# A change to a kernel

A Trainium2 kernel in Tile. Each change is traced through the code before it is run; then its result is given, and at the end why.

## The inputs

From the reference program:

~~~python
D_MODEL = 1024
BATCH = 1
SEQ = 256
DEPTH = 2
CTX_LEN = 256
GRID_W = 64
EPS = 1e-6
N_MOD = 6
HEAD_DIM = 64
ATTN_WIDTH = D_MODEL // 2
N_HEADS = ATTN_WIDTH // HEAD_DIM
N_KV_HEADS = 2
Q_PER_KV = N_HEADS // N_KV_HEADS
ROPE_THETA = 10000.0
ATTN_BLOCK = 128
SSD_WIDTH = D_MODEL - ATTN_WIDTH
SSD_HEAD_DIM = 64
SSD_HEADS = SSD_WIDTH // SSD_HEAD_DIM
SSD_GROUPS = 2
HEADS_PER_GROUP = SSD_HEADS // SSD_GROUPS
D_STATE = 128
CONV_WIDTH = 5
SSD_CHUNK = 128
D_FF = -(-8 * D_MODEL // (3 * 256)) * 256
Q_DIM = N_HEADS * HEAD_DIM
KV_DIM = N_KV_HEADS * HEAD_DIM
BC_DIM = SSD_GROUPS * D_STATE
XBC_DIM = SSD_WIDTH + 2 * BC_DIM
IN_DIM = Q_DIM + 2 * KV_DIM + SSD_WIDTH + XBC_DIM + SSD_HEADS
IN_SPLITS = (Q_DIM, Q_DIM + KV_DIM, Q_DIM + 2 * KV_DIM, Q_DIM + 2 * KV_DIM + SSD_WIDTH,
             Q_DIM + 2 * KV_DIM + SSD_WIDTH + XBC_DIM)
N_HEADS_2 = D_MODEL // HEAD_DIM
N_KV_HEADS_2 = 4
GROUP = N_HEADS_2 // N_KV_HEADS_2
RMS_EPS = 1e-6
NEG_INF = -1e30
def setup_inputs(seed=0):
    out = dict(first_inputs(seed))
    for name, value in second_inputs(seed + 1).items():
        if name != "x":
            out[name + "_2"] = value
    return out
def setup_inputs(seed=0):
    import zlib
    import numpy as np
    out = dict(_drawn_inputs(seed))
    spreads = {}
    factors = {'q_norm': 8.0,
     'k_norm': 8.0,
     'conv_b': 3.399,
     'd_skip': 2.742,
     'attn_gain_2': 3.714,
     'b_ada_2': 3.697,
     'kv_gain_2': 8.0,
     'b_kv_ada_2': 8.0,
     'cmp_pe_k_2': 5.642}
    for name, (base, spread) in spreads.items():
        noise = np.random.default_rng([zlib.crc32(name.encode()), seed]).standard_normal(out[name].shape)
        drawn = base * np.exp(spread * noise) if base else spread * noise
        out[name] = jnp.asarray(drawn.astype(out[name].dtype))
    for name, factor in factors.items():
        out[name] = (out[name] * factor).astype(out[name].dtype)
    return out
~~~

## The kernel

This version passes the check below. Parts that the changes do not touch are left out, as marked.

~~~python
import inspect
from contextlib import ExitStack, contextmanager
import numpy as np
import concourse.bass as bass
import concourse.tile as tile
from concourse import mybir
from concourse._compat import with_exitstack
F32 = mybir.dt.float32
F32R = mybir.dt.float32r
BF16 = mybir.dt.bfloat16
I32 = mybir.dt.int32
AF = mybir.ActivationFunctionType
ALU = mybir.AluOpType
AX = mybir.AxisListType
D = 1024
# ... lines 16 to 25 left out
C_ID, C_UF, C_UB, C_MF, C_MB = 0, 128, 256, 384, 512
# ... lines 27 to 43 left out
def shape_constants():
# ... lines 45 to 53 left out
    for t in range(2):
        tok = t * 128 + p
        ang = np.concatenate([(tok // 64)[:, None].astype(np.float32) * freqs,
                              (tok % 64)[:, None].astype(np.float32) * freqs], axis=1).astype(np.float64)
# ... lines 58 to 74 left out
class Prog:
# ... lines 76 to 99 left out
    def wk(self, *shape):
        n = int(np.prod(shape))
        t = self.wkp.tile([128, 520], F32, name="wk")[:, :n]
        if len(shape) == 1:
            return t
        names = "abc"[:len(shape)]
        return t.rearrange(f"p ({' '.join(names)}) -> p {' '.join(names)}", **dict(zip(names, shape)))
# ... lines 107 to 153 left out
    def setup(self):
# ... lines 155 to 158 left out
        self.ident = cons[:, C_ID:C_ID + 128]
        self.identr = self.cp.tile([128, 128], F32R, name="identr")
        nc.scalar.copy(self.identr, self.ident)
        self.ones = self.cp.tile([128, 128], F32, name="ones")
        nc.vector.memset(self.ones, 1.0)
# ... lines 164 to 171 left out
        for g in range(4):
            rows = self.wk(128)
            n = min(128, VEC_N - g * 128)
            nc.scalar.dma_start(rows[:n], a["vec"][g * 128:g * 128 + n])
            nc.tensor.transpose(pt[:, g * 128:g * 128 + n], rows[:n], self.ident[:n, :n])
# ... lines 177 to 192 left out
        for st, j, name in ((self.st1, 0, "c"), (self.st1, 1, "c_ctx"), (self.st2, 0, "c_2")):
            x = self.column(name)
            th = self.sm.tile([128, 8], F32, name="th")
            nc.scalar.activation(th, x, AF.Tanh, scale=0.5)
            nc.vector.tensor_scalar(th, th, 0.5, 0.5, op0=ALU.mult, op1=ALU.add)
# ... lines 198 to 216 left out
    def matvec_pe(self, w, c0, st, nd, dest, bname, boff):
# ... lines 218 to 229 left out
        for b in range(4):
            nc.tensor.transpose(pt[:, b * 128:b * 128 + 128], sb[:, b * 128:b * 128 + 128], self.ident)
# ... lines 232 to 238 left out
    def matvec_dve(self, w, c0, st, nd, dest, bname, boff):
        nc = self.nc
        accs = [self.mvp.tile([128, UNIT], F32, name="mv", bufs=4) for _ in range(2)]
        for hf in range(3 - nd):
            for k in range(KD):
                raw = self.matvec_unit(w, c0 + hf * UNIT, k)
                for cnd in range(nd):
                    acc = accs[hf + cnd]
                    with self.tc.issue_after(self.hold.ins) if self.hold else ExitStack():
                        if k == 0:
                            nc.vector.tensor_scalar(acc, raw, st[:, k, cnd:cnd + 1], None, op0=ALU.mult)
                        else:
                            nc.vector.scalar_tensor_tensor(acc, raw, st[:, k, cnd:cnd + 1], acc, op0=ALU.mult, op1=ALU.add)
                yield
        bank = self.bank("tr", 2)
        for g in range(4):
            nc.tensor.matmul(bank[32 * g:32 * g + 32, :], self.ones[:, 0:32], accs[g // 2][:, (g % 2) * 512:(g % 2) * 512 + 512],
# ... lines 256 to 259 left out
        for b in range(4):
            nc.tensor.transpose(pt[:, b * 128:b * 128 + 128], sb[:, b * 128:b * 128 + 128], self.ident)
# ... lines 262 to 268 left out
    def row_bcast(self, dst, col8):
        nc = self.nc
        for hf in range(2):
            b = self.bank()
            for k in range(4):
                kk = hf * 4 + k
                nc.tensor.matmul(b[:, k * 128:(k + 1) * 128], col8[:, kk:kk + 1].to_broadcast([128, 128]),
                                 self.ident, start=True, stop=True)
            self.evac(dst[:, hf * 512:hf * 512 + 512], b)
    def in_turn(self, name, op, after=None):
# ... lines 279 to 296 left out
    def unit(self, view, a, b, raw=None, after=None):
# ... lines 298 to 301 left out
        with self.tc.high_priority():
# ... lines 303 to 309 left out
            self.in_turn("hi", lambda: nc.scalar.copy(hl[:, 0], raw), after and after[0])
# ... lines 311 to 333 left out
    def rstd(self, ss, n, inv_n):
        nc = self.nc
        v, y, t = (self.small(name, n) for name in ("rs_v", "rs_y", "rs_t"))
        nc.vector.tensor_scalar(v, ss, inv_n, EPS, op0=ALU.mult, op1=ALU.add)
        nc.vector.tensor_scalar(t.bitcast(I32), v.bitcast(I32), 1, None, op0=ALU.logical_shift_right)
        nc.vector.tensor_scalar(y.bitcast(I32), t.bitcast(I32), -1.0, float(0x5F3759DF), op0=ALU.mult, op1=ALU.add)
        for _ in range(3):
            nc.vector.scalar_tensor_tensor(t, y, -0.5, y, op0=ALU.mult, op1=ALU.mult)
            nc.vector.tensor_mul(t, t, v)
            nc.vector.scalar_tensor_tensor(y, t, 1.5, y, op0=ALU.add, op1=ALU.mult)
# ... lines 344 to 348 left out
    def split_evac(self, hi, lo, src, scale=None, bias=None, keep=None):
# ... lines 350 to 354 left out
        if scale is None:
            nc.vector.tensor_copy(t, src)
        elif bias is None:
            nc.vector.tensor_scalar(t, src, scale, None, op0=ALU.mult)
        else:
            nc.vector.tensor_scalar(t, src, scale, bias, op0=ALU.mult, op1=ALU.add)
        nc.scalar.copy(hi, t)
        nc.vector.tensor_sub(lo, t, hi)
    def rs32(self, ss):
        v, r = self.sm.tile([128, 1], F32, name="rs_s", bufs=4), self.sm.tile([128, 1], F32, name="rs_r", bufs=4)
        self.nc.vector.scalar_tensor_tensor(v, ss[:, 0:1], D * EPS, ss[:, 1:2], op0=ALU.add, op1=ALU.add)
# ... lines 366 to 374 left out
    def prenorm(self, xs, dests):
# ... lines 376 to 380 left out
        for k0 in range(0, KD, per):
# ... lines 382 to 387 left out
            for A, sh, hT, col in dests:
                t = self.wk(per, n)
                for k in range(per):
                    kk = k0 + k
                    src = pt[:, k * n:k * n + n]
                    if k0 // per % 2:
                        nc.scalar.activation(t[:, k], src, AF.Identity, bias=sh[:, kk:kk + 1], scale=A[:, kk:kk + 1])
                    else:
                        nc.vector.tensor_scalar(t[:, k], src, A[:, kk:kk + 1], sh[:, kk:kk + 1], op0=ALU.mult, op1=ALU.add)
                hi, lo = (hT[:, i, k0:k0 + per, col:col + n] for i in range(2))
                nc.scalar.copy(hi, t)
                nc.vector.tensor_sub(lo, t, hi)
    def diagonal(self, x, r=None):
        d = self.sm.tile([128, 128], F32, name="diag", bufs=3)
        self.mark = self.nc.vector.tensor_scalar(d, self.ident, self.rs32(self.ssx[id(x)]) if r is None else r, 32.0,
                                                 op0=ALU.mult, op1=ALU.mult)
        return d
    def settle_pair(self, xs, srcs, row, post, w0):
# ... lines 406 to 410 left out
        def update(t, h):
            x = half(xs[t], h)
            if post:
                nc.vector.scalar_tensor_tensor(x, m[t, h], r[t], x, op0=ALU.mult, op1=ALU.add)
# ... lines 415 to 449 left out
    def settle(self, x, src, row, post):
# ... lines 451 to 460 left out
        if post:
            r = self.rs32(ss)
            for t, h in zip(m, self.halves(x)):
                nc.vector.scalar_tensor_tensor(h, t, r, h, op0=ALU.mult, op1=ALU.add)
# ... lines 465 to 471 left out
    def affine(self, w, sc):
        t = self.tiny("affine", 8)
        self.nc.vector.scalar_tensor_tensor(t, sc, 1.0, w, op0=ALU.add, op1=ALU.mult)
        return t
    def rope_tabs(self, dst, cos, sin, w=None, scale=1.0):
        nc = self.nc
        for h in range(2):
            nc.vector.tensor_scalar(dst[:, 0, h * 32:h * 32 + 32], cos, scale, None, op0=ALU.mult)
        nc.vector.tensor_scalar(dst[:, 1, 0:32], sin, -scale, None, op0=ALU.mult)
        nc.vector.tensor_scalar(dst[:, 1, 32:64], sin, scale, None, op0=ALU.mult)
# ... lines 482 to 485 left out
    def rope(self, dst, src, H, tab, out=None):
        nc = self.nc
        t2 = self.wk(8, 64)[:, :H]
        for h in range(2):
            nc.vector.tensor_mul(t2[:, :, h * 32:h * 32 + 32], src[:, :, 32 - h * 32:64 - h * 32],
                                 tab[:, 1, h * 32:h * 32 + 32].unsqueeze(1).to_broadcast([128, H, 32]))
        nc.vector.tensor_mul(dst, src, tab[:, 0].unsqueeze(1).to_broadcast([128, H, 64]))
# ... lines 493 to 495 left out
    def put_keys(self, pool, kS, d, H, t):
        nc = self.nc
        st = pool.tile([128, 2, H, 2, 64], F32R, name="kst")
        d2 = d.unsqueeze(2).to_broadcast([128, H, 2, 64])
        nc.scalar.copy(st[:, 0], d2)
        nc.vector.tensor_sub(st[:, 1], d2, st[:, 0])
        st = st.bitcast(F32)
        sl = slice(t * 128, t * 128 + 128)
        for i, copy in enumerate((nc.scalar.copy, nc.vector.tensor_copy)):
            p = self.bank("tr", 2)
            for h in range(H):
                nc.tensor.transpose(p[:, h * 128:h * 128 + 128], st[:, i, h].rearrange("p a d -> p (a d)"), self.ident)
            copy(kS[i][:, :, sl], p[:, :H * 128].rearrange("p (h n) -> p h n", h=H))
    def query_stack(self, pool, d, H):
        nc = self.nc
        qS = pool.tile([128, 8, 128], F32R, name="qS", bufs=2)[:, :H]
        for g in range(0, H, 4):
# ... lines 513 to 517 left out
            for h in range(4):
                nc.tensor.transpose(pt[:, h * 128:h * 128 + 128], st[:, h].rearrange("p a d -> p (a d)"), self.ident)
# ... lines 520 to 530 left out
    def attention_group(self, g, hb, nk, nkt, q_of, k_of, v_of, mask, o_of, sums):
        nc = self.nc
        st = {}
        def scores():
            sb = self.bank()
            if mask is not None:
                nc.tensor.matmul(sb[:, :hb * nk], self.identr, mask.unsqueeze(1).to_broadcast([128, hb, nk]),
# ... lines 538 to 544 left out
            nc.vector.tensor_reduce(nmx[:, :hb], sb[:, :hb * nk].rearrange("p (h k) -> p h k", h=hb), axis=AX.X,
# ... lines 546 to 548 left out
            for j in range(hb):
                nc.scalar.activation(pr[:, j * nk:(j + 1) * nk], sb[:, j * nk:(j + 1) * nk], AF.Exp,
                                     bias=nmx[:, j:j + 1], accum_out=sm[:, g + j:g + j + 1])
            st["pr"] = pr
        def turn():
            pr = st["pr"]
            tb = self.bank("tr", 2)
            for j in range(hb * nkt):
                nc.tensor.transpose(tb[:, j * 128:j * 128 + 128], pr[:, j * 128:j * 128 + 128], self.ident)
# ... lines 558 to 568 left out
    def to_mixT(self, mixT, k0, t, x, scale=None, diag=None):
        nc = self.nc
        pt = self.bank("tr", 2)
        for j in range(4):
            if diag is None:
                nc.tensor.transpose(pt[:, j * 128:j * 128 + 128], x[:, j * 128:j * 128 + 128], self.ident)
# ... lines 575 to 577 left out
        if scale is None:
            nc.vector.tensor_copy(f, pt)
        else:
            nc.vector.tensor_mul(f.rearrange("p (k n) -> p k n", k=4), pt.rearrange("p (k n) -> p k n", k=4),
                                 scale.unsqueeze(2).to_broadcast([128, 4, 128]))
        f = f.rearrange("p (k n) -> p k n", k=4)
        hi = mixT[:, 0, k0:k0 + 4, t * 128:t * 128 + 128]
        nc.scalar.copy(hi, f)
        nc.vector.tensor_sub(mixT[:, 1, k0:k0 + 4, t * 128:t * 128 + 128], f, hi)
    def block1_mixer(self, l, hT, mix_fill, scope):
# ... lines 588 to 602 left out
        with tc.tile_pool(name=f"mix{l}", bufs=1) as big:
# ... lines 604 to 618 left out
            def head_ss(t, src, h0, H):
                junk = self.wk(H * 64)
                nc.scalar.activation(junk, src, AF.Square)
                nc.vector.tensor_reduce(ss[:, t, h0:h0 + H], junk.rearrange("p (h d) -> p h d", d=64), axis=AX.X,
                                        op=ALU.add)
            kS = self.key_stacks(big, 2, 512)
            decay, sums = self.ssd_decay(l, big, dt_sb)
            def head_norm(t, src, h0, H, r, w, i):
                sv = src.rearrange("p (h d) -> p h d", d=64)
                nc.vector.tensor_mul(sv, sv, r.unsqueeze(2).to_broadcast([128, H, 64]))
                if t < 2:
                    self.rope(self.wk(8, 64)[:, :H], sv, H, tabs[:, t, i], sv)
                else:
                    nc.vector.tensor_mul(sv, sv, w.unsqueeze(1).to_broadcast([128, H, 64]))
                return sv
            def keys():
# ... lines 635 to 640 left out
                nc.vector.tensor_reduce(ss[:, :, 8:10], sq, axis=AX.X, op=ALU.add)
                r = self.rstd(ss[:, :, 8:10], (4, 2), 1.0 / 64)
                nc.vector.tensor_mul(kk, kk, r.unsqueeze(3).to_broadcast([128, 4, 2, 64]))
                t1, t2 = self.wk(2, 2, 64), self.wk(2, 2, 64)
                kl = kk[:, 0:2]
                for h in range(2):
                    sl = slice(32 * h, 32 * h + 32)
                    nc.vector.tensor_mul(t2[:, :, :, sl], kl[:, :, :, 32 - 32 * h:64 - 32 * h],
                                         tabs[:, :, 1, 1, sl].unsqueeze(2).to_broadcast([128, 2, 2, 32]))
                nc.vector.tensor_mul(t1, kl, tabs[:, :, 1, 0].unsqueeze(2).to_broadcast([128, 2, 2, 64]))
                nc.vector.tensor_add(kl, t1, t2)
                nc.vector.tensor_mul(kk[:, 2:4], kk[:, 2:4], kw.unsqueeze(1).unsqueeze(1).to_broadcast([128, 2, 2, 64]))
                for tp in range(2):
                    k2 = kk[:, 2 * tp:2 * tp + 2]
                    hi, lo = (self.wk(4, 2, 64).bitcast(F32R) for _ in range(2))
                    hv, lv = (x.rearrange("p (t h) c d -> p t h c d", t=2) for x in (hi, lo))
                    for t in range(2):
                        d2 = k2[:, t].unsqueeze(2).to_broadcast([128, 2, 2, 64])
# ... lines 659 to 661 left out
                    for j in range(4):
                        c = slice(128 * j, 128 * j + 128)
                        nc.tensor.transpose(pa[:, c], hi.bitcast(F32)[:, j].rearrange("p a d -> p (a d)"), self.ident)
                        nc.tensor.transpose(pb[:, c], lo.bitcast(F32)[:, j].rearrange("p a d -> p (a d)"), self.ident)
# ... lines 666 to 679 left out
            for t, b in zip(outs, self.lin_tok(xT, outs, a["w_z"][l], 512)):
                th = self.wk(512)
                nc.scalar.activation(th, b, AF.Tanh, scale=0.5)
                nc.vector.scalar_tensor_tensor(zs[:, t], th, 1.0, b, op0=ALU.add, op1=ALU.mult)
# ... lines 684 to 687 left out
            def conv_tile(f):
# ... lines 689 to 700 left out
                def conv():
                    pad, acc = st["pad"], self.wk(2, 256)
                    cw = lambda tap: self.column("conv_w", 40 * l + 8 * tap + f, 40 * l + 8 * tap + f + 1)
                    nc.scalar.activation(acc[:, :nseg], pad[:, :nseg, 0:256], AF.Identity, scale=cw(0),
                                         bias=self.column("conv_b", 8 * l + f, 8 * l + f + 1))
                    for tap in range(1, 5):
                        nc.vector.scalar_tensor_tensor(acc[:, :nseg], pad[:, :nseg, tap:tap + 256], cw(tap),
                                                       acc[:, :nseg], op0=ALU.mult, op1=ALU.add)
                    av = acc.rearrange("p s n -> p (s n)")[:, :n]
                    th = self.wk(512)
                    nc.scalar.activation(th[:, :n], av, AF.Tanh)
                    st["d"] = dst = av if f < 4 else (bT[:, f - 4] if f < 6 else cT[:, f - 6, :n])
                    nc.vector.scalar_tensor_tensor(dst, th[:, :n], 1.0, av, op0=ALU.add, op1=ALU.mult)
                def turn():
                    dst = st["d"]
                    pt = self.bank("tr", 2)
                    for t in tl:
                        nc.tensor.transpose(pt[:, t * 128:t * 128 + 128], dst[:, t * 128:t * 128 + 128], self.ident)
                    o = xs_tok[:, :, f * 128:f * 128 + 128] if f < 4 else b_tok[:, :, (f - 4) * 128:(f - 3) * 128]
                    self.evac(o, pt.rearrange("p (t n) -> p t n", t=4))
                return [project, conv, turn] if f < 6 else [project, conv]
            mixT = None
            stacks = {}
            def prep(t):
                if t in outs:
                    stacks[t] = self.query_stack(big, q_sb[t].rearrange("p (h d) -> p h d", d=64), 8)
            def att_tile(t):
                st = {}
                ks, kts = (slice(0, 512), tl) if t < 2 else (slice(256, 512), [2, 3])
                def get(name, make):
                    if name not in st:
                        st[name] = make()
                    return st[name]
                def norm():
                    rs = self.tiny("rsum", 8)
                    nc.vector.reciprocal(rs, st["sums"])
                    st["att"] = self.wk(512)
                    self.heads_out(st["att"], st["o"], rs)
                units = self.attention(
                    8, 128 * len(kts), lambda h: stacks[t][:, h],
                    lambda h: (kS[0][:, h // 4, ks], kS[1][:, h // 4, ks]),
                    lambda h, kt: kv[:, kts[kt], 128 + 64 * (h // 4):192 + 64 * (h // 4)],
                    None, lambda: get("o", lambda: self.bank("o", 2)), lambda: get("sums", lambda: self.tiny("sums", 8)),
                    [norm, lambda: to_mix(t, st["att"])])
                self.along(units, lambda: prep(t + 1), 3 if last else 4)
                return units
            def to_mix(t, x):
                nonlocal mixT
                if mixT is None:
                    mixT = self.split_cols()
                self.to_mixT(mixT, 0, t, x)
            sums()
            ssd = self.ssd(l, big, xs_tok, b_tok, bT, cT, outs)
            prep(outs[0])
            att = [att_tile(t) for t in outs]
            convs = [conv_tile(f) for f in (0, 1, 2, 3, 4, 6, 5, 7)]
            n_head = 7 if last else 5
            head, tail = att[0][:n_head], [u for x in att for u in x][n_head:]
            for u in tail:
                u.append(lambda: self.fill(mix_fill))
            if not last:
                ssd[0][1] = lambda f=ssd[0][1]: (f(), self.fill(1))
            self.pipeline(self.merge(head, convs) + self.merge(tail, ssd), (1, 2) if last else (1, 3))
        return mixT, outs, lambda: self.ssd_finish(l, zs, mixT, outs)
    def softplus(self, d, n):
        nc = self.nc
        t = [self.wk(n) for _ in range(4)]
        u, s, z, p = t
        nc.scalar.activation(u, d, AF.Abs)
        nc.scalar.activation(u, u, AF.Exp, scale=-1.0)
        nc.vector.tensor_scalar(s, u, 2.0, None, op0=ALU.add)
        nc.vector.reciprocal(s, s)
        nc.vector.tensor_mul(s, s, u)
        nc.vector.tensor_mul(z, s, s)
        nc.vector.tensor_scalar(p, z, 2.0 / 17, None, op0=ALU.mult)
        for k in (15, 13, 11, 9, 7, 5, 3, 1):
            nc.vector.scalar_tensor_tensor(p, p, 2.0 / k, s if k == 1 else z, op0=ALU.add, op1=ALU.mult)
        nc.vector.scalar_tensor_tensor(d, d, 0.0, p, op0=ALU.max, op1=ALU.add)
    def ssd_decay(self, l, big, dv):
        nc, cons = self.nc, self.cons
        bc = lambda ap, *shape: ap.to_broadcast(list(shape))
        tri = [cons[:, C_UF:C_UF + 128], cons[:, C_UB:C_UB + 128]]
        strict = [cons[:, C_MF:C_MF + 128], cons[:, C_MB:C_MB + 128]]
# ... lines 784 to 790 stand in the diff
                nc.vector.tensor_tensor(d[:, i], dv, bc(self.hvec("dt_bias_" + nm, l).unsqueeze(1), 128, 4, 8), op=ALU.add)
                nc.scalar.activation(A[:, 8 * i:8 * i + 8], self.hvec("a_log_" + nm, l), AF.Exp)
            self.softplus(d.rearrange("p a t h -> p (a t h)"), 64)
            for i in range(2):
                nc.vector.scalar_tensor_tensor(ad[:, i], d[:, i], -1.0, bc(A[:, 8 * i:8 * i + 8].unsqueeze(1), 128, 4, 8),
# ... lines 796 to 801 stand in the diff
                                     ad[:, i].rearrange("p t h -> p (t h)"), start=True, stop=True)
            nc.scalar.activation(ec.rearrange("p a b t h -> p (a b t h)"), cum[:, 0:192], AF.Exp)
# ... lines 804 to 810 stand in the diff
        cbm, xd, h = {}, {}, [None, None]
        def chunk_cb(t):
            b = self.bank()
            for g in range(2):
                nc.tensor.matmul(b[:, g * 128:g * 128 + 128], bT[:, g, t * 128:t * 128 + 128],
                                 cT[:, g, t * 128:t * 128 + 128], start=True, stop=True)
            m = big.tile([128, 2, 2, 128], F32, name="cbm", bufs=2)
            for i in range(2):
                nc.vector.tensor_mul(m[:, i], b[:, 0:256].rearrange("p (g n) -> p g n", g=2),
                                     bc(tri[i].unsqueeze(1), 128, 2, 128))
            cbm[t] = m
        def xdt(t, i):
            x = self.wk(8, 64)
            nc.vector.tensor_mul(x, heads(xs_tok[:, t]), bc(d[:, i, t].unsqueeze(2), 128, 8, 64))
            return x
# ... lines 826 to 838 stand in the diff
                    chunk_cb(t)
                if g == 0:
                    xd[t, i] = xdt(t, i)
                nc.vector.tensor_mul(st["sx"], st["sx"], bc(cbm[t][:, i, g].unsqueeze(1), 128, 4, 128))
            def product():
                if "b" not in yb:
                    yb["b"] = self.bank("o", 2)
                for j in range(4):
                    hh = 4 * g + j
                    nc.tensor.matmul(yb["b"][:, hh * 64:hh * 64 + 64], st["sx"][:, j], xd[t, i][:, hh],
                                     start=(i == 0 and hh == 0), stop=(i == 1), skip_group_check=True)
            return [decay, mask, product]
        def collect(t, yb):
            y = self.yp.tile([128, 512], F32, name="qy", bufs=4)
            nc.vector.tensor_mul(heads(y), heads(xs_tok[:, t]), bc(self.hvec("d_skip", l).unsqueeze(2), 128, 8, 64))
            nc.vector.tensor_add(y, y, yb["b"])
            ysum[t] = y
        def chain(i, t, first):
            st = {}
            def products():
                if t in outs and not first:
                    b = self.bank()
                    for g in range(2):
                        nc.tensor.matmul(b[:, g * 256:g * 256 + 256], cT[:, g, t * 128:t * 128 + 128],
                                         h[i][:, g * 256:g * 256 + 256], start=True, stop=True)
                    st["y"] = b
                if t == (1, 0)[i]:
                    return
                xe = self.wk(8, 64)
                de = self.tiny("de", 8)
                nc.vector.tensor_mul(de, ec[:, i, 1, t], d[:, i, t])
                nc.vector.tensor_mul(xe, heads(xs_tok[:, t]), bc(de.unsqueeze(2), 128, 8, 64))
                b = self.bank()
                for g in range(2):
                    nc.tensor.matmul(b[:, g * 256:g * 256 + 256], b_tok[:, t, g * 128:g * 128 + 128],
                                     xe[:, 4 * g:4 * g + 4].rearrange("p h d -> p (h d)"), start=True, stop=True)
                if first:
                    h[i] = big.tile([128, 512], F32, name=f"h{i}")
                    nc.scalar.copy(h[i], b)
                else:
                    st["h"] = b
            def update():
                if "y" in st:
                    yi = self.wk(8, 64)
                    nc.vector.tensor_mul(yi, heads(st["y"]), bc(ec[:, i, 0, t].unsqueeze(2), 128, 8, 64))
                    nc.vector.tensor_add(heads(ysum[t]), heads(ysum[t]), yi)
                if "h" in st:
                    nc.vector.tensor_mul(heads(h[i]), heads(h[i]), bc(ec[:, i, 2, t].unsqueeze(2), 128, 8, 64))
                    nc.vector.tensor_add(h[i], h[i], st["h"])
            return [products, update]
        units = []
        for t in outs:
            yb = {}
            for i in range(2):
                for g in range(2):
                    units.append(intra(t, i, g, yb))
            units[-1].append(lambda t=t, yb=yb: collect(t, yb))
        chains = [[2, 3, 0, 1], [3, 2, 1, 0]]
        for step in range(4):
            for i in range(2):
                units.append(chain(i, chains[i][step], step == 0))
        return units
    def ssd_finish(self, l, zs, mixT, outs):
        nc, ysum = self.nc, self.ysum
        nw = self.column("ssd_norm", 4 * l, 4 * l + 4)
        for pair in ([2, 3], [0, 1]):
            pair = [t for t in pair if t in outs]
            if not pair:
                continue
            ss, r = (self.sm.tile([128, 2], F32, name=n, bufs=2) for n in ("ssy", "rsy"))
            for i, t in enumerate(pair):
                y = ysum[t]
                nc.vector.scalar_tensor_tensor(y, y, 0.5, zs[:, t], op0=ALU.mult, op1=ALU.mult)
                self.sumsq(ss[:, i:i + 1], y)
            nc.vector.tensor_scalar(ss, ss, 1.0 / 512, EPS, op0=ALU.mult, op1=ALU.add)
            nc.gpsimd.tensor_tensor(r, ss, self.mhalf2[:, :2], op=ALU.pow)
            for i, t in enumerate(pair):
                diag = self.wk(128)
                nc.vector.tensor_scalar(diag, self.ident, r[:, i:i + 1], None, op0=ALU.mult)
                self.to_mixT(mixT, 4, t, ysum[t], nw, diag)
    def lin_wide(self, xT, groups, w, kt, after, fill=0, between=None):
        for gi, tiles in enumerate(groups):
            banks = [[self.bank("o", 2) if gi and not i else self.bank() for _ in range(2)] for i in range(len(tiles))]
            def mul(i, k, u):
                for hf in range(2):
                    self.mm3(banks[i][hf], xT(k, tiles[i]), (u[0][:, hf], u[1][:, hf]), k == 0, k == kt - 1)
            unit = lambda k: self.unit(w[k * 128:(k + 1) * 128, :], 2, 512)
# ... lines 926 to 940 left out
    def out_proj(self, xT, groups, w, xs, rows, post, nxt, between=None, w0=None):
        def after(tiles, banks):
            if len(groups) == 1:
                nxt(None)
                self.settle_pair(xs[:2], banks, rows[0], post, w0)
            else:
                for t, b in zip(tiles, banks):
                    self.settle(xs[t], b, rows[t // 2], post)
            nxt(tiles)
        self.lin_wide(xT, groups, w, KD, after, 0, between)
    def gate_rows(self, pool, mod, j, w, conds):
        rows = []
        for c in range(conds):
# ... lines 954 to 960 left out
            rows.append(row)
        return rows
    def ffn(self, name, xs, hT, w_gate, w_up, w_down, row_fn, post, fills, order, nxt, need=(), w0=None):
# ... lines 964 to 967 left out
        with tc.tile_pool(name=name, bufs=1) as big:
            part = [big.tile([128, D], F32, name=f"m{t}") for t in tiles] if n == 512 else None
            na = 8192 // (2 * n)
            for hi, (f0, f1) in enumerate(halves):
# ... lines 972 to 996 left out
                lead = 3 if hi == 0 and len(order) > 1 else 0
# ... lines 998 to 1009 left out
                if hi == len(halves) - 1:
                    self.drain(*need)
                    rows = row_fn(big)
                if hi < len(halves) - 1:
# ... lines 1014 to 1018 left out
                def after(pair, banks):
                    if part is None:
                        nxt(None)
                        self.settle_pair(xs, banks, rows[0], post, w0)
                        nxt(pair)
                        return
                    for t, b in zip(pair, banks):
# ... lines 1026 to 1029 left out
                        self.settle(xs[t], b, rows[t // 2], post)
                    nxt(pair)
                self.lin_wide(gk, [p for p in ([0, 1], [2, 3]) if p[0] < len(xs)], w_down[1][f0 * 128:f1 * 128], nf, after, fills[-1])
    def positions_tables(self):
# ... lines 1034 to 1040 left out
        nc.tensor.transpose(pt[:, 0:2], pf, self.ident[0:2, 0:2])
# ... lines 1042 to 1049 left out
        for parts in ((c1, c2, c3, float(2 * np.pi - c1 - c2 - c3)), (c1, float(2 * np.pi - c1))):
            nc.vector.tensor_scalar(n, ang, float(1.0 / (2 * np.pi)), None, op0=ALU.mult)
            nc.vector.tensor_scalar(n, n, 12582912.0, None, op0=ALU.add)
            nc.vector.tensor_scalar(n, n, 12582912.0, None, op0=ALU.subtract)
            for c in parts:
                nc.vector.scalar_tensor_tensor(ang, n, -c, ang, op0=ALU.mult, op1=ALU.add)
# ... lines 1056 to 1058 left out
        nc.scalar.activation(cs, n, AF.Sin, bias=self.half_pi, scale=-1.0)
        for t in range(2):
            self.rope_tabs(self.tab2[:, t, 0], cs[:, t], sn[:, t], scale=0.125)
            self.rope_tabs(self.tab2[:, t, 1], cs[:, t], sn[:, t])
    def heads_out(self, dst, o_bank, coef, add=None):
        nc = self.nc
        ov = o_bank.rearrange("p (h d) -> p h d", d=64)
        cv = coef.unsqueeze(2).to_broadcast([128, 8, 64])
        if add is None:
# ... lines 1068 to 1072 left out
    def masks2(self):
        self.causr = self.cp.tile([128, 256], F32R, name="causr")
        self.nc.scalar.activation(self.causr[:, 0:128], self.ident, AF.Copy, scale=0.0)
# ... lines 1076 to 1078 left out
    def dsa(self, hT):
# ... lines 1080 to 1083 left out
        with tc.tile_pool(name="dsa", bufs=1) as big:
# ... lines 1085 to 1097 left out
            with tc.tile_pool(name="dsa_i", bufs=1) as bi:
# ... lines 1099 to 1109 left out
                def index(t):
# ... lines 1111 to 1115 left out
                    for g in range(0, 8, hb):
# ... lines 1117 to 1123 left out
                        nc.scalar.activation(rel, sb, AF.Relu)
# ... lines 1125 to 1149 left out
                for t in tl:
                    wd.append(bi.tile([128, 8, 128], F32, name=f"wd{t}"))
                    for h in range(8):
                        nc.scalar.activation(wd[t][:, h], self.ident, AF.Copy, scale=ik[:, t, 64 + h:65 + h])
# ... lines 1154 to 1174 left out
    def att_job(self, mixT, t, hf, q_of, prep, branches, first=None):
        nc = self.nc
        nk = 128 * (t + 1)
        st = {}
# ... lines 1179 to 1181 left out
        for b, (kS, v_of, mask, coef) in enumerate(branches):
# ... lines 1183 to 1186 left out
            def norm(b=b, coef=coef):
# ... lines 1188 to 1191 left out
                add = "att" in st
                if not add:
                    st["att"] = self.wk(512)
                self.heads_out(st["att"], st["o", b], rs, add=add or None)
# ... lines 1196 to 1202 left out
    def compress(self, big, which, src):
        nc, a = self.nc, self.a
        st = {}
        def blocks():
            xT2 = big.tile([128, 4, 256], F32, name="cmp_xT")
            for t in range(2):
                dd = self.wk(4, 2, 64)
                nc.vector.tensor_copy(dd, src[:, t].rearrange("p (h d) -> p h d", d=64).unsqueeze(2).to_broadcast([128, 4, 2, 64]))
                pt = self.bank("tr", 2)
                for h in range(4):
                    nc.tensor.transpose(pt[:, h * 128:h * 128 + 128], dd[:, h].rearrange("p a d -> p (a d)"), self.ident)
# ... lines 1214 to 1221 left out
            for i in range(0, 16, 8):
                f = self.wk(8, 4, 15)
                x = xT2[:, :, 2 * i:2 * i + 240].rearrange("p h (n j) -> p j h n", j=16)[:, ::2]
                nc.vector.tensor_add(f, x, pe[:, i:i + 8].unsqueeze(2).unsqueeze(3).to_broadcast([128, 8, 4, 15]))
                nc.scalar.copy(xsv[:, 0, i:i + 8, :, 0:15], f)
                nc.vector.tensor_sub(xsv[:, 1, i:i + 8, :, 0:15], f, xsv[:, 0, i:i + 8, :, 0:15])
        def hidden():
# ... lines 1229 to 1239 left out
            nc.vector.tensor_scalar(u, u, 0.044715, 1.0, op0=ALU.mult, op1=ALU.add)
            nc.vector.tensor_mul(u, u, x)
            nc.scalar.activation(u, u, AF.Tanh, scale=float(np.sqrt(2 / np.pi)))
            nc.vector.scalar_tensor_tensor(x, u, 1.0, x, op0=ALU.add, op1=ALU.mult)
        def columns():
            x = st["x"]
            pt = self.bank("tr", 2)
            for j in range(2):
                nc.tensor.transpose(pt[:, j * 64:j * 64 + 64], x[:, j * 128:j * 128 + 128], self.ident[0:64, 0:64])
# ... lines 1249 to 1252 left out
    def nsa(self, hT, ahead):
# ... lines 1254 to 1258 left out
        with tc.tile_pool(name="nsa", bufs=1) as big:
# ... lines 1260 to 1276 left out
            def queries(w, n, H, ng):
                wd = ng + 64 * H
                for t, b in zip(tl, self.lin_tok(xT, tl, w, wd)):
                    if ng:
                        nc.scalar.activation(gt[:, t], b[:, 0:48], AF.Tanh, scale=0.5)
# ... lines 1282 to 1291 left out
            def compressed_values():
                for j in range(2):
                    nc.vector.tensor_copy(hr[:, j], hv[:, j].unsqueeze(2).to_broadcast([128, 4, 8, 16]))
# ... lines 1295 to 1299 left out
                for h in range(4):
                    blk = cons[:, C_BLK + 4 * (h % 2):C_BLK + 4 * (h % 2) + 4].unsqueeze(2).to_broadcast([128, 4, 64])
                    nc.vector.tensor_mul(
                        vbd[:, h // 2, 256 * (h % 2):256 * (h % 2) + 256].rearrange("p (a d) -> p a d", a=4),
                        b[:, h * 64:h * 64 + 64].unsqueeze(1).to_broadcast([128, 4, 64]), blk)
# ... lines 1305 to 1327 left out
            with tc.tile_pool(name="nsaq", bufs=1) as bq:
# ... lines 1329 to 1334 left out
                def job(n, t, hf):
                    gv = gt[:, t, 24 * hf:24 * hf + 24].rearrange("p (h b) -> p b h", b=3)
                    def coef(i):
                        def f(c):
                            nc.vector.scalar_tensor_tensor(c, gv[:, i], 1.0, c, op0=ALU.add, op1=ALU.mult)
# ... lines 1340 to 1345 left out
                    def compressed(st):
                        def scores():
                            qS = stacks[n]
                            sb = self.bank()
                            nc.tensor.matmul(sb[:, 0:128], self.identr,
                                             self.cmpr[:, 16 * t:16 * t + 16].unsqueeze(1).to_broadcast([128, 8, 16]),
# ... lines 1352 to 1359 left out
                            nc.vector.tensor_reduce(mx, sv, axis=AX.X, op=ALU.max)
                            pr = self.wk(8, 16)
                            nc.vector.tensor_tensor(pr, sv, mx.unsqueeze(2).to_broadcast([128, 8, 16]), op=ALU.subtract)
                            nc.scalar.activation(pr, pr, AF.Exp)
                            st["cs"] = self.tiny("csums", 8)
                            nc.vector.tensor_reduce(st["cs"], pr, axis=AX.X, op=ALU.add)
                            st["pr"] = pr
                        def turn():
                            tb = self.bank("tr", 2)
                            nc.tensor.transpose(tb[:, 0:128], st["pr"].rearrange("p h n -> p (h n)"), self.ident)
# ... lines 1370 to 1411 left out
    def moe_mixer(self, entry):
# ... lines 1413 to 1416 left out
        with ExitStack() as pools:
            big = iota = wr = rows = A = sh = bias = Ar = sel = gate = pos = cnt = cnti = None
            def ahead():
                nonlocal big, iota, wr, rows, A, sh, bias, Ar, sel, gate, pos, cnt, cnti
                big = pools.enter_context(tc.tile_pool(name="moe", bufs=1, side="right"))
# ... lines 1422 to 1434 left out
                nc.vector.tensor_mul(wr, wr, A.unsqueeze(2).to_broadcast([128, 8, NE]))
                yield
                rows = big.tile([128, D], F32, name="row_a")
                self.row_bcast(rows, mod[:, 0, 16:24])
                yield
                Ar = self.halves(big.tile([128, D], F32, name="row_b"))
                for hf in range(2):
                    b = self.bank("tr", 2)
                    for k in range(4):
                        kk = hf * 4 + k
                        nc.tensor.matmul(b[:, k * 128:(k + 1) * 128], A[:, kk:kk + 1].to_broadcast([128, 128]),
                                         self.ident, start=True, stop=True)
# ... lines 1447 to 1466 left out
            def finish(tiles, banks):
                rk, lgb = self.bank("o", 2), self.bank()
                rs, tp, m8s, exs, ins = {}, {}, {}, {}, {}
                def columns(t, hf):
                    tp[t, hf] = self.bank("tr", 2)
                    for k in range(4):
                        c = (4 * hf + k) * 128
                        nc.tensor.transpose(tp[t, hf][:, k * 128:k * 128 + 128], xs[t][:, c:c + 128], self.ident)
# ... lines 1475 to 1489 left out
                def choose(t):
                    lg, m8, mr = self.tiny("lg", NE), self.tiny("m8", 8), self.tiny("mr", NE)
                    nc.vector.scalar_tensor_tensor(lg, lgb[:, t * 8:t * 8 + NE], rs[t], bias, op0=ALU.mult, op1=ALU.add)
# ... lines 1493 to 1497 left out
                def place_(t):
                    if t:
                        nc.tensor.matmul(rk[:, 8:16], self.ones, sel[:, 0], start=True, stop=False)
                    nc.tensor.matmul(rk[:, 8 * t:8 * t + 8], before, sel[:, t], start=(t == 0), stop=True)
                    nc.vector.tensor_scalar(pos[:, t], sel[:, t], -10000.0, 10000.0, op0=ALU.mult, op1=ALU.add)
# ... lines 1503 to 1505 left out
                def weights(t):
# ... lines 1507 to 1509 left out
                    nc.scalar.activation(ex, lg, AF.Exp, bias=nm)
                    ins["act"] = nc.scalar.activation(z, m8[:, 1:2], AF.Exp, bias=nm)
                    nc.vector.tensor_scalar(z, z, 1.0, None, op0=ALU.add)
# ... lines 1513 to 1516 left out
                with self.in_order():
                    self.settle(xs[0], banks[0], rows, False)
# ... lines 1519 to 1523 left out
                    self.settle(xs[1], banks[1], rows, False)
# ... lines 1525 to 1547 left out
                for t in tiles:
                    nc.tensor.matmul(rk[:, 16:24], self.ones, sel[:, t], start=(t == 0), stop=(t == 1))
                nc.vector.tensor_reduce(cnt, rk[:, 16:24], axis=AX.X, op=ALU.max)
# ... lines 1551 to 1564 left out
            def expert(e, s0):
                pick = lambda tile_: lambda k: (tile_[:, 0, k], tile_[:, 1, k])
# ... lines 1567 to 1571 left out
                def gather():
# ... lines 1573 to 1577 left out
                    for t in tl:
                        nc.tensor.transpose(tb[:, t * 128:t * 128 + 128], oh[:, t].bitcast(F32), self.ident)
# ... lines 1580 to 1582 left out
                    for g in range(2):
# ... lines 1584 to 1592 left out
                        nc.vector.tensor_add(f, b.rearrange("p (k n) -> p k n", k=4),
                                             sh[:, 4 * g:4 * g + 4].unsqueeze(2).to_broadcast([128, 4, 128]))
# ... lines 1595 to 1610 left out
                def turn(c):
                    hh = st.pop(c)
                    tb = self.bank("tr", 2)
                    for j in range(4):
                        nc.tensor.transpose(tb[:, j * 128:j * 128 + 128], hh[:, j * 128:j * 128 + 128], self.ident)
# ... lines 1616 to 1635 left out
                def scatter():
                    for t in tl:
                        for i in range(2):
# ... lines 1639 to 1642 left out
                            nc.vector.scalar_tensor_tensor(x, b, gate[:, t, e:e + 1], x, op0=ALU.mult, op1=ALU.add)
# ... lines 1644 to 1694 left out
        st = {}
# ... lines 1696 to 1705 left out
    def block2(self, entry):
# ... lines 1707 to 1712 left out
        nxt, st = self.entry(xs, conds)
        with tc.tile_pool(name="op2", bufs=1) as op:
            rows = self.gate_rows(op, mod, 2, None, 1)
            self.out_proj(mx, [[0, 1]], a["a_w_out_2"][0], xs, rows, False, nxt, None, (a["ffn_w_gate_2"][0][0], 8, 128))
# ... lines 1717 to 1724 left out
    def block1(self):
# ... lines 1726 to 1753 left out
        for l in range(2):
            mod = mods[l]
            last = l == 1
            nco = 1 if last else 2
            scope = ExitStack()
            mixT, outs, finish = self.block1_mixer(l, entry["hT"], 0.3 if l else 0.9, scope)
            self.drain(*(second if last else first[2:3]))
            self.settle_fillers()
            mx = lambda k, t: (mixT[:, 0, k, t * 128:t * 128 + 128], mixT[:, 1, k, t * 128:t * 128 + 128])
            order = [[0, 1]] if last else [[2, 3], [0, 1]]
            nxt, st = ffn_entry(l, nco, () if last else first[3:5])
            def between():
                finish()
                scope.close()
            with tc.tile_pool(name=f"op{l}", bufs=1) as op:
                rows = self.gate_rows(op, mod, 2, self.column("norm_mix_post", 8 * l, 8 * l + 8), nco)
                self.out_proj(mx, order, a["w_out"][l], xs, rows, True, nxt, between, (a["w_gate"][l][0], 8, 128))
            if last:
                md = self.mod_a[0]
                conds = lambda: [[(self.affine(self.column("attn_gain_2", 0, 8), md[:, 0, 8:16]), md[:, 0, 0:8], 0)]]
                nxt, entry = self.entry(xs, conds, self.ada[0])
            else:
                nxt, entry = mix_entry(1, second[:2])
            row_fn = lambda pool: self.gate_rows(pool, mod, 5, self.column("norm_ffn_post", 8 * l, 8 * l + 8), nco)
            self.ffn(f"ffn{l}", xs[:len(outs)], st["hT"], a["w_gate"][l], a["w_up"][l], (a["w_down_first"], a["w_down"][l]), row_fn, True,
                     (1.7, 0) if last else (4, 1, 0), order, nxt, () if last else first[5:], (a["w_ik"][0], 2, 328))
        return entry
@with_exitstack
def tile_kernel(ctx, tc, a, out):
    p = Prog(ctx, tc, a, out)
    p.setup()
    p.x = [p.cp.tile([128, D], F32, name=f"x{i}") for i in range(2)]
    for i in range(2):
        p.nc.scalar.dma_start(p.x[i], a["x"][0, i * 128:(i + 1) * 128])
    p.positions_tables()
    p.masks2()
    with tc.tile_pool(name="h", bufs=4) as p.hp:
        with tc.tile_pool(name="mv", bufs=1) as p.mvp:
            with tc.tile_pool(name="xc", bufs=1) as xcp:
                p.xc = [xcp.tile([128, D], F32, name=f"xc{i}") for i in range(2)]
                for i in range(2):
                    p.nc.scalar.dma_start(p.xc[i], a["ctx"][0, i * 128:(i + 1) * 128])
                entry = p.block1()
            entry = p.block2(entry)
        p.moe_mixer(entry)
def host_arrays(inputs):
    d = {k: np.ascontiguousarray(v) for k, v in inputs.items()}
    vec = np.concatenate([d.pop(n).reshape(-1, 128) for n, _ in VEC], axis=0)
    heads = np.concatenate([d.pop(n).reshape(-1) for n, _ in HEADS])
    d["vec"] = np.ascontiguousarray(vec)
    d["heads"] = np.ascontiguousarray(heads)
    d["router"] = np.ascontiguousarray(d.pop("moe_w_router_2").reshape(8, 128, NE).transpose(1, 0, 2))
    cat = lambda w, *cols: np.ascontiguousarray(np.concatenate([w[..., a:b] for a, b in cols], axis=-1))
    def units(w, n, kn):
        *lead, K, N = w.shape
        i = len(lead)
        w = w.reshape(*lead, K // (128 * kn), kn, 128, N // n, n)
        w = w.transpose(*range(i), i + 3, i, i + 2, i + 1, i + 4)
        return np.ascontiguousarray(w.reshape(*lead, N // n, K // (128 * kn), 128, kn * n))
    w = d.pop("w_in")
    d["w_q"], d["w_z"] = units(w[..., 0:512], 512, 2)[:, 0], units(w[..., 768:1280], 512, 2)[:, 0]
    d["w_conv"] = units(w[..., 1280:2304], 128, 8)[:, :, 0]
    d["w_kvdt"] = units(cat(w, (512, 768), (2304, 2312)), 264, 2)[:, 0]
    for name in ("w_gate", "w_up", "ffn_w_gate_2", "ffn_w_up_2"):
        d[name] = units(d[name], 128, 8)[:, :, 0]
    d["w_down_first"] = units(d["w_down"][0, :11 * 128], 512, 1)
    w = d.pop("a_w_in_2")[0]
    d["w_ik"] = units(cat(w, (2048, 2120), (1024, 1280)), 328, 2)[0]
    d["w_iq"], d["w_dsa_v"] = units(w[:, 1536:2048], 512, 2)[0], units(w[:, 1280:1536], 256, 4)[0]
    d["w_dsa_q"] = units(w[:, 0:1024], 512, 2)
    w = d.pop("b_w_q_2")[0]
    d["w_nsa_g"], d["w_nsa_q"] = units(cat(w, (1024, 1072), (0, 256)), 304, 2)[0], units(w[:, 256:1024], 384, 2)
    d["w_kv_2"] = units(d["w_kv_2"], 512, 2)
    for name in ("cmp_w1_k_2", "cmp_w1_v_2"):
        d[name] = units(d[name], 256, 4)[0]
    for name in ("moe_w_gate_2", "moe_w_up_2"):
        d[name] = units(d[name][0], 512, 2)
    d["cons"] = shape_constants()
    return d
def kernel(**inputs):
    import concourse.bacc as _bacc
# ... lines 1835 to 1841 stand in the diff
        aps[name] = nc.dram_tensor(f"in_{name}_dram", a.shape, mybir.dt.from_np(a.dtype), kind="ExternalInput").ap()
    out = nc.dram_tensor("out_0_dram", (256, D), F32, kind="ExternalOutput").ap()
    with _tile.TileContext(nc) as tc:
        tile_kernel(tc, aps, out)
    r = _run(nc, [feed], core_ids=[0])
    return r.results[0]["out_0_dram"].reshape(1, 256, D)
~~~

## The check

Each version is built for the chip and then run in the instruction-level simulator with its race detector on. The run must end, and the outputs must be finite and agree with the reference within bounds. A version can fail by a data race, a semaphore race, a deadlock, NaN or inf, wrong values, a read of memory that it has not written, or a refusal by the build. The simulator fills memory that was never written with NaN and refuses most reads of bytes that still belong to an earlier tile. Tile gives a tile its slot at its first write; tiles of one tag take their slots in the order in which the code first writes them, while other ready work may be reordered; a deadlock over slots is found when the kernel is built.

## Change 1, to the kernel above

~~~diff
--- before.py
+++ after.py
@@ -784,7 +784,9 @@
         d = big.tile([128, 2, 4, 8], F32, name="d")
         ad = big.tile([128, 2, 4, 8], F32, name="ad")
         ec = big.tile([128, 2, 3, 4, 8], F32, name="ec")
-        self.decay_tiles = tri, strict, d, ad, ec
+        stat, mov = (big.tile([128, 2, 128], F32R, name=n) for n in ("seg_s", "seg_m"))
+        pick = big.tile([128, 32], F32, name="seg_p")
+        self.decay_tiles = tri, strict, d, ad, ec, (stat, mov, pick)
         def steps():
             A = self.tiny("A", 16)
             for i, nm in enumerate(("fwd", "bwd")):
@@ -796,6 +798,22 @@
                                                op0=ALU.mult, op1=ALU.mult)
         def sums():
             cum = self.bank("o", 2)
+            ad4 = self.wk(2, 4, 32)
+            for i in range(2):
+                nc.gpsimd.tensor_copy(ad4[:, i], bc(ad[:, i].rearrange("p t h -> p (t h)").unsqueeze(1), 128, 4, 32))
+                nc.tensor.matmul(cum[:, 256 + 128 * i:384 + 128 * i], ad4[:, i].rearrange("p k c -> p (k c)"), tri[i],
+                                 start=True, stop=True)
+            rows = cum[:, 256:512].rearrange("p (i n) -> p i n", i=2)
+            hi = self.wk(2, 128).bitcast(F32R)
+            one = bc(self.ones[:].unsqueeze(1), 128, 2, 128)
+            nc.scalar.copy(hi, rows)
+            nc.scalar.copy(mov[0:32], hi[0:32])
+            nc.vector.tensor_sub(mov[32:64], rows[32:64], hi[32:64])
+            nc.scalar.copy(mov[64:128], one[64:128])
+            nc.scalar.copy(stat[0:64], one[0:64])
+            nc.scalar.activation(stat[64:96], hi[64:96], AF.Copy, scale=-1.0)
+            nc.vector.tensor_sub(stat[96:128], hi[96:128], rows[96:128])
+            nc.vector.tensor_reduce(pick, self.ident.rearrange("p (k c) -> p c k", k=4), axis=AX.X, op=ALU.add)
             for i in range(2):
                 for j, m in enumerate((tri[i], strict[i], self.ones)):
                     nc.tensor.matmul(cum[:, (i * 3 + j) * 32:(i * 3 + j + 1) * 32], m,
@@ -804,7 +822,7 @@
         return steps, sums
     def ssd(self, l, big, xs_tok, b_tok, bT, cT, outs):
         nc = self.nc
-        tri, strict, d, ad, ec = self.decay_tiles
+        tri, strict, d, ad, ec, (stat, mov, pick) = self.decay_tiles
         bc = lambda ap, *shape: ap.to_broadcast(list(shape))
         heads = lambda ap: ap.rearrange("p (h d) -> p h d", d=64)
         self.ysum = ysum = {}
@@ -826,13 +844,14 @@
         def intra(t, i, g, yb):
             st = {}
             def decay():
-                sr = self.wk(4, 128)
-                nc.gpsimd.tensor_mul(sr, bc(ad[:, i, t, 4 * g:4 * g + 4].unsqueeze(2), 128, 4, 128),
-                                     bc(tri[i].unsqueeze(1), 128, 4, 128))
+                sr = self.wk(4, 128).bitcast(F32R)
+                nc.gpsimd.tensor_mul(sr, bc(mov[:, i].bitcast(F32).unsqueeze(1), 128, 4, 128),
+                                     bc(pick[:, 8 * t + 4 * g:8 * t + 4 * g + 4].unsqueeze(2), 128, 4, 128))
                 b = self.bank()
-                nc.tensor.matmul(b, strict[i], sr.rearrange("p h n -> p (h n)"), start=True, stop=True)
+                nc.tensor.matmul(b, stat[:, i], sr.rearrange("p h n -> p (h n)"), start=True, stop=True)
                 sx = self.wk(4, 128)
-                nc.scalar.activation(sx.rearrange("p h n -> p (h n)"), b, AF.Exp)
+                nc.scalar.activation(sx.rearrange("p h n -> p (h n)"), b, AF.Relu, scale=-1.0)
+                nc.scalar.activation(sx, sx, AF.Exp, scale=-1.0)
                 st["sx"] = sx
             def mask():
                 if i == g == 0:
@@ -1835,7 +1854,7 @@
     import concourse.tile as _tile
     from concourse.bass_utils import run_bass_kernel_spmd as _run
     arrays = host_arrays(inputs)
-    nc = _bacc.Bacc("TRN2", target_bir_lowering=False, num_devices=1)
+    nc = _bacc.Bacc("TRN2", target_bir_lowering=False, num_devices=1, dynamic_dma_scratch_size=1024)
     aps, feed = {}, {}
     for name, a in arrays.items():
         feed[f"in_{name}_dram"] = a
~~~

### Trace

1. The diff, in order.
   - `ssd_decay` adds three tiles in `big`: `seg_s` and `seg_m` ([128,2,128] F32R) and `seg_p` ([128,32] F32). All three are added to `decay_tiles`.
   - `sums` takes two `wk` tiles (`ad4`, `hi`), uses columns 256:512 of the `cum` bank, and fills `stat`, `mov` and `pick`.
   - `ssd` unpacks the longer tuple.
   - `decay` builds `sr` from `mov` and `pick`, multiplies by `stat[:, i]`, then applies Relu and Exp.
   - `Bacc` receives `dynamic_dma_scratch_size=1024`.

2. New tiles and names. `name=n` gives two distinct names, and the same generator form serves "ssy" and "rsy". They cost 1024 + 1024 + 128 = 2176 bytes per partition before padding. The pool total cannot be formed from the printed lines. If the last hunk's number is bytes per partition, it returns far more than this from the 16 KiB descriptor scratch. Six items are stored, the sixth a triple, and `ssd` unpacks six. `self.ssd(...)` follows `sums()` in the code, so the tuple and contents exist by then.

3. First loop of `sums`. `ad[:, i]` flattens to 32 columns c = 8t + h and is broadcast to [128,4,32]. The GpSimd copy goes SBUF to SBUF, so the engine's PSUM ban is not touched. For i = 0 the matmul takes lhsT [128,128] (column 32k + c) and rhs `tri[0]` [128,128] into `cum[:, 256:384]`; i = 1 goes into 384:512. The result at partition 32k + c, column n is C[c,n] = sum over p of ad[p,c]·tri[p,n], repeated for k = 0..3. Columns end at 512, exactly 2 KiB, one bank. Who writes `ad`? `steps` does, and the old matmul in the same function already consumes it there.

4. Can the later `start=True` matmuls into columns 0:192 damage `rows`? The Trainium skill's PSUM page says the first-matmul flag clears written bits over the bank and leaves data bytes alone. Each group here is one matmul, so no partial sum depends on those bits. ScalarE and VectorE read `rows` in the bank that TensorE writes next. That would be a collision if unordered, but Tile serializes any same-bank pair of engines within a tensor. Closed.

5. Row coverage of the split.
   - `mov`: 0:32 is hi, 32:64 is rows − hi, 64:128 is one.
   - `stat`: 0:64 is one, 64:96 is −hi, 96:128 is hi − rows.

   All 128 partitions of both, over both i, are written before any matmul. `hi` is written on all 128 partitions by `nc.scalar.copy(hi, rows)`. Each subtraction takes one PSUM input and one SBUF input, so the limit of one PSUM tensor input holds, and the two start at the same partition (32, or 96). Slices start at 0, 32, 64 or 96, with 32 or 64 partitions each. Destinations are SBUF. No VectorE op has two SBUF inputs in different quadrants.

6. `pick`. `self.ident` rearranged to "p c k" with k = 4 is [128,32,4], and the sum over k yields 1 where p mod 32 = c, otherwise 0. Output is F32, so no low-precision accumulation arises.

7. `decay` indices. First unit, t = 0, i = 0, g = 0: pick columns 0:4. Middle, t = 2, g = 1: 20:24, head 4 to 7 of chunk 2. Last, t = 3, g = 1: 28:32, inside 32. `sr[p,j,n]` = mov[p,i,n]·pick[p,c], nonzero only on the four partitions c, 32+c, 64+c, 96+c. The matmul gives b[m,(j,n)] = hi(n) + lo(n) − hi(m) − lo(m), that is C[c,n] − C[c,m]. Both operands are F32R; `sr` is written through an F32R view by GpSimd from SBUF only. The output is 512 columns, one bank.

8. Does this equal the old value? Formerly it was the sum of strict[p,m]·ad[p]·tri[p,n]. The constants' definition is left out; from the names and the prefix/suffix use, forward tri is p ≤ n and strict is p > m, giving C[n] − C[m] for m ≤ n. Backward mirrors this with p ≥ n and p < m. On the wanted triangle the two expressions agree.

9. On the other triangle, the old sum was 0 and Exp gave 1. Now C[n] − C[m] is positive because `ad` is −d times a positive A. Can Exp overflow to inf and then meet a mask zero as NaN? `AF.Relu, scale=-1.0` yields max(−b,0), and the second activation yields exp(−max(−b,0)), at most 1. So unwanted entries become 1 and are zeroed by `cbm`, which carries `tri`. Closed by the Relu line.

10. Precision. The difference of prefixes cancels, unlike the direct segment sum. The hi/lo split retains most of an fp32 value, accumulation is fp32, and one and pick are exact. The error scales with |C| times fp32 rounding; for |C| in the hundreds this is around 1e-5 in the exponent. The check's bounds are not printed, so a small doubt stays.

11. Slots. `ad4` is last read by the second new matmul and `hi` by the last subtraction; neither needs a later `wk` tile for release. `decay` still takes `sr` then `sx`, as formerly, and the added in-place Exp only lengthens `sx`. The three new `big` tiles are separate. `cum` still holds one "o" bank until the Exp into `ec`. No wait cycle forms.

12. In-place `activation(sx, sx, ...)` reads and writes the same tile on ScalarE after the Relu; Tile tracks the read-after-write between the 2-D and 3-D views and supplies the wait.

13. The scratch argument. The Trainium skill's DMA page ties that carveout to descriptor rings of DMAs issued from GpSimd; SP and ACT DMAs do not use it. Every printed `dma_start` is on `nc.scalar`. The weight-load lines are left out, so a GpSimd DMA there cannot be excluded, nor can a lower bound on this argument in the builder.

14. Weighing. No printed line yields a certain fault. The riskiest new access is the partition-sliced fill of `stat` and `mov` from `rows` in a bank that TensorE writes again, closed by same-bank serialization and full partition coverage. Remaining doubt is the scratch size and the cancellation. The forecast is that the version passes.

Verdict before the run: it passes the check (chance of passing: 75 in 100).

### Result

The version passed the check. It also gave the right result on a Trainium2 chip.

## Why change 1 passed

A near version produced NaN or inf:

~~~text
NonfiniteError: dt.float32@mm_1532_set:[[512, 128], [1, 512]]_acted has 3717 nonfinite elements, 5.67169189453125%
~~~

From that version to this one:

~~~diff
--- before.py
+++ after.py
@@ -851,5 +851,6 @@
                 nc.tensor.matmul(b, stat[:, i], sr.rearrange("p h n -> p (h n)"), start=True, stop=True)
                 sx = self.wk(4, 128)
-                nc.scalar.activation(sx.rearrange("p h n -> p (h n)"), b, AF.Exp)
+                nc.scalar.activation(sx.rearrange("p h n -> p (h n)"), b, AF.Relu, scale=-1.0)
+                nc.scalar.activation(sx, sx, AF.Exp, scale=-1.0)
                 st["sx"] = sx
             def mask():
@@ -858,6 +859,5 @@
                 if g == 0:
                     xd[t, i] = xdt(t, i)
-                nc.vector.scalar_tensor_tensor(st["sx"], st["sx"], 1.0, bc(cbm[t][:, i, g].unsqueeze(1), 128, 4, 128),
-                                               op0=ALU.min, op1=ALU.mult)
+                nc.vector.tensor_mul(st["sx"], st["sx"], bc(cbm[t][:, i, g].unsqueeze(1), 128, 4, 128))
             def product():
                 if "b" not in yb:
~~~

The riskiest place is the unwanted triangle. The segment sum is now a difference of prefixes: `stat[:, i]` against `sr` gives C[n] − C[m], where the old product with `strict[i]` was, by the names of the left-out constants, zero outside the wanted triangle. There the difference is positive, since `ad` carries the factor -1.0 over positive terms, and a bare Exp can overflow fp32.

The near version did that: `activation(..., b, AF.Exp)` straight from the bank, with `op0=ALU.min` against 1.0 only afterwards in `mask`. Its message reports 3717 nonfinite elements in a tensor of 128 by 512 = 65536 (5.67 per cent) whose name ends in `_acted`. That fits this Exp's output, 4·128 = 512 columns wide, and the two versions differ only in the clamp before the Exp and the minimum after it. The minimum would have capped an inf, but the check stops at the nonfinite result itself.

In this version `AF.Relu, scale=-1.0` forms max(−b, 0), and the second activation forms exp of its negative, at most 1. Nothing nonfinite is produced, and `tensor_mul` with `cbm` zeroes the unwanted entries. The rule, that inf on the way fails, comes from the check's text and the message. The fill of `stat` and `mov` covers 128 partitions before use.

The trace in hindsight. Step 9 decided it: it asked about overflow and closed it with the Relu line. Step 5 stands: the two inputs of each subtraction start at 32 and 32, or at 96 and 96. Steps 8 and 13 rested on left-out lines: the constants' triangles, and the weight loads with the builder's floor for the scratch argument. The pass settles in the simulator the doubts on cancellation and scratch size, and the chip's right result settles them there for these inputs.

To carry over. When a masked exponential's argument becomes a difference of prefix sums, check the sign on the masked side and that the clamp comes before the Exp, because a later minimum or mask does not undo a nonfinite intermediate for this check.
